# A change to a kernel

A Trainium2 kernel in Tile. Each change is traced through the code before it is run; then its result is given, and at the end why.

## The inputs

From the reference program:

~~~python
D_MODEL = 1024
BATCH = 1
SEQ = 1024
DEPTH = 2
A_HEADS = 4
A_DK = 128
A_DV = 128
CONV_K = 4
B_HEADS = 4
B_DK = 128
B_DV = 128
CHUNK = 64
C_HEADS = 16
C_KV_HEADS = 4
C_GROUP = C_HEADS // C_KV_HEADS
C_HD = 64
WINDOW = 128
ROPE_THETA = 10000.0
D_FF = 4 * D_MODEL
PLE_DIM = 256
EPS = 1e-6
N_EVEN = (DEPTH + 1) // 2
N_ODD = DEPTH // 2
A_QK = A_HEADS * A_DK
A_V = A_HEADS * A_DV
B_QK = B_HEADS * B_DK
B_V = B_HEADS * B_DV
A_CONV_CH = 2 * A_QK + A_V
A_COLS = 2 * A_QK + A_V + 2 * A_HEADS + A_V
B_COLS = 2 * B_QK + B_V + 2 * B_HEADS + B_V
IN_COLS = A_COLS + B_COLS
MIX_AB = A_V + B_V
C_Q = C_HEADS * C_HD
C_KV = C_KV_HEADS * C_HD
C_COLS = C_Q + 2 * C_KV
kernel_name = "hybrid_deltanet_mlstm_swa_trunk"
F32 = jnp.float32
_drawn_inputs = setup_inputs
def setup_inputs(seed: int = 0) -> dict:
    key = jax.random.key(seed)
    ks = jax.random.split(key, 24)
    nrm = jax.random.normal
    x = nrm(ks[0], (BATCH, SEQ, D_MODEL), F32)
    p = nrm(ks[1], (DEPTH, BATCH, SEQ, PLE_DIM), F32)
    positions = jnp.broadcast_to(jnp.arange(SEQ, dtype=jnp.int32), (BATCH, SEQ))
    norm_gains = 1.0 + 0.05 * nrm(ks[2], (DEPTH, 4, D_MODEL), F32)
    w_in_ab = nrm(ks[3], (N_EVEN, D_MODEL, IN_COLS), F32) * D_MODEL ** -0.5
    conv_a = nrm(ks[4], (N_EVEN, CONV_K, A_CONV_CH), F32) * CONV_K ** -0.5
    a_log = jnp.log(jax.random.uniform(ks[5], (N_EVEN, A_HEADS), F32, 1.0, 16.0))
    dt = jnp.exp(jax.random.uniform(ks[6], (N_EVEN, A_HEADS), F32, np.log(1e-3), np.log(1e-1)))
    dt_bias = dt + jnp.log(-jnp.expm1(-dt))
    norm_a = 1.0 + 0.05 * nrm(ks[7], (N_EVEN, A_DV), F32)
    i_bias_b = 0.1 * nrm(ks[8], (N_EVEN, B_HEADS), F32)
    f_bias_b = 3.0 + 0.5 * nrm(ks[9], (N_EVEN, B_HEADS), F32)
    norm_b = 1.0 + 0.05 * nrm(ks[10], (N_EVEN, B_HEADS, B_DV), F32)
    w_out_ab = nrm(ks[11], (N_EVEN, MIX_AB, D_MODEL), F32) * MIX_AB ** -0.5
    w_qkv_c = nrm(ks[12], (N_ODD, D_MODEL, C_COLS), F32) * D_MODEL ** -0.5
    b_qkv_c = 0.02 * nrm(ks[13], (N_ODD, C_COLS), F32)
    sinks_c = nrm(ks[14], (N_ODD, C_HEADS), F32)
    w_o_c = nrm(ks[15], (N_ODD, C_Q, D_MODEL), F32) * C_Q ** -0.5
    b_o_c = 0.02 * nrm(ks[16], (N_ODD, D_MODEL), F32)
    w_up = nrm(ks[17], (DEPTH, D_MODEL, D_FF), F32) * D_MODEL ** -0.5
    w_down = nrm(ks[18], (DEPTH, D_FF, D_MODEL), F32) * D_FF ** -0.5
    w_ple = nrm(ks[19], (DEPTH, PLE_DIM, D_MODEL), F32) * PLE_DIM ** -0.5
    w_ple_gate = nrm(ks[20], (DEPTH, D_MODEL, D_MODEL), F32) * D_MODEL ** -0.5
    return {"x": x, "p": p, "positions": positions, "norm_gains": norm_gains,
            "w_in_ab": w_in_ab, "conv_a": conv_a, "a_log": a_log, "dt_bias": dt_bias,
            "norm_a": norm_a, "i_bias_b": i_bias_b, "f_bias_b": f_bias_b, "norm_b": norm_b,
            "w_out_ab": w_out_ab, "w_qkv_c": w_qkv_c, "b_qkv_c": b_qkv_c, "sinks_c": sinks_c,
            "w_o_c": w_o_c, "b_o_c": b_o_c, "w_up": w_up, "w_down": w_down,
            "w_ple": w_ple, "w_ple_gate": w_ple_gate}
def setup_inputs(seed=0):
    import zlib
    import numpy as np
    out = dict(_drawn_inputs(seed))
    spreads = {}
    factors = {'i_bias_b': 8.0, 'sinks_c': 3.888}
    for name, (base, spread) in spreads.items():
        noise = np.random.default_rng([zlib.crc32(name.encode()), seed]).standard_normal(out[name].shape)
        drawn = base * np.exp(spread * noise) if base else spread * noise
        out[name] = __import__('jax').numpy.asarray(drawn.astype(out[name].dtype))
    for name, factor in factors.items():
        out[name] = (out[name] * factor).astype(out[name].dtype)
    return out
~~~

## The kernel

This version passes the check below. Parts that the changes do not touch are left out, as marked.

~~~python
from contextlib import ExitStack
import numpy as np
import concourse.bass as bass
import concourse.tile as tile
from concourse import mybir
from concourse._compat import with_exitstack
F32 = mybir.dt.float32
F32R = mybir.dt.float32r
I32 = mybir.dt.int32
AF = mybir.ActivationFunctionType
ALU = mybir.AluOpType
AX = mybir.AxisListType
PSUM = bass.MemoryType.PSUM
DRAM = bass.MemoryType.DRAM
P = 128
T = 1024
D = 1024
KT = D // P
HT = 512
NC = T // P
# ... lines 21 to 32 left out
G_CONV = 64
G_NA = 112
G_NB = 113
G_BQKV = 117
G_BO = 127
G_N = 135
R_GB = 0
R_ALOG = 16
# ... lines 41 to 46 stand in the diff
        nc = self.nc
        self.cp = ctx.enter_context(tc.tile_pool(name="cp", bufs=1))
# ... lines 49 to 55 stand in the diff
        self.par = cp.tile([P, G_N], F32, name="par")
        nc.sync.dma_start(out=self.par, in_=io["par"])
        self.row = cp.tile([P, R_N], F32, name="row")
        nc.sync.dma_start(out=self.row, in_=io["row"].partition_broadcast(P))
        self.ident = self.cst[:, C_ID:C_ID + P]
# ... lines 61 to 64 left out
        self.pw_dram = self.dp.tile([2, 2, KT, P, HT], F32, name="pw_dram")
        self.mix_dram = self.dp.tile([KT, P, T], F32, name="mix_dram")
    def gain(self, layer, j, k):
        c = G_GAIN + (layer * 4 + j) * KT + k
# ... lines 69 to 78 stand in the diff
        raw = self.wp.tile([P, n, P], F32, tag="wraw", name=name + "r", bufs=2)
        nc.sync.dma_start(out=raw, in_=src)
        hi = pool.tile([P, n, P], F32R, tag=tag + "h", name=name + "h")
        lo = pool.tile([P, n, P], F32R, tag=tag + "l", name=name + "l")
        nc.scalar.copy(hi, raw)
        nc.gpsimd.tensor_tensor(lo, raw, hi.bitcast(F32), ALU.subtract)
        return hi, lo
    def mm3(self, ps, w, a, n=KT):
        mm = self.nc.tensor.matmul
        for k in range(n):
            mm(ps, w[0][:, k, :], a[0][:, k, :], start=k == 0, stop=False)
            mm(ps, w[0][:, k, :], a[1][:, k, :], start=False, stop=False)
# ... lines 91 to 101 stand in the diff
        nc.vector.tensor_tensor(u, u, xh, ALU.mult)
        nc.vector.scalar_tensor_tensor(y, u, 1.5, y, ALU.add, ALU.mult)
        return y
    def sumsq(self, pool, srcs, name):
# ... lines 106 to 112 stand in the diff
                nc.vector.tensor_copy(s, q)
# ... lines 114 to 116 left out
    def split(self, hi, lo, x):
        self.nc.scalar.copy(hi, x)
        self.nc.vector.tensor_tensor(lo, x, hi.bitcast(F32), ALU.subtract)
    def prenorm(self, pool, srcs, layer, j, name):
        nc = self.nc
# ... lines 122 to 128 stand in the diff
    def postnorm(self, pool, acc, s, layer, j, old, name, keep):
        nc = self.nc
# ... lines 131 to 161 stand in the diff
        t = pool.tile([P, n], F32, tag="rsqt", name=name + "t", bufs=2)
# ... lines 163 to 169 left out
    def gates(self, pool, hn):
        nc = self.nc
        raw = self.wp.tile([P, KT, P], F32, tag="wraw", name="wgr", bufs=2)
# ... lines 173 to 178 left out
        tiny = self.cp
        grow = pool.tile([16, T], F32, tag="pre", name="grow", bufs=3)
        for h in range(2):
# ... lines 182 to 188 stand in the diff
        gb = self.row[:, R_GB:R_GB + 16]
        nc.vector.tensor_tensor(gt, gp[:, 0:128].rearrange("p (c j) -> p c j", j=16),
# ... lines 191 to 199 left out
        nc.scalar.activation(ex, ex, AF.Exp, scale=-1.0)
        s = tiny.tile([P, NC, 8], F32, name="g_s")
        s2 = tiny.tile([P, NC, 8], F32, name="g_s2")
# ... lines 203 to 220 left out
        rows = []
# ... lines 222 to 228 stand in the diff
            rows.append(r)
# ... lines 230 to 244 stand in the diff
        nc.vector.tensor_copy(last, lps[:, 0:96].rearrange("p (c j) -> p c j", j=12))
# ... lines 246 to 254 left out
        tt = nc.vector.tensor_tensor
# ... lines 256 to 262 left out
        tt(eo[:, 5], eo[:, 4], mprev, ALU.add)
        tt(eo[:, 4], eo[:, 4], w, ALU.add)
        nc.vector.tensor_scalar(eo[:, 6], M, -1.0, None, ALU.mult)
# ... lines 266 to 272 stand in the diff
        self.brow = self.dp.tile([4, 4, T], F32, name="brow_d")
# ... lines 274 to 280 left out
    def proj(self, blk, hn, name):
        w = self.wsplit(self.io["w_in"][blk], "w", name)
        out = []
        for h in range(2):
            ps = self.mmps(f"{name}{h}")
            self.mm3(ps, w, hn[h])
            out.append(ps)
# ... lines 288 to 294 stand in the diff
        nc.sync.dma_start(out=eb, in_=self.brow[kind + 1, hd:hd + 1, :].partition_broadcast(P))
# ... lines 296 to 300 left out
    def conv_silu(self, pool, out, ps, ch, name):
# ... lines 302 to 307 left out
        for j in (2, 1, 0):
            s = 3 - j
            nc.vector.scalar_tensor_tensor(out[:, s:], x[:, :T - s], w[j], out[:, s:], ALU.mult, ALU.add)
# ... lines 311 to 335 stand in the diff
        tt = nc.vector.tensor_tensor
        scr = self.dp.tile([2, 4, NC, 32, 32], F32, tag="scr", name=name + "scr", bufs=2)
# ... lines 338 to 344 stand in the diff
        nc.gpsimd.memset(Yd.rearrange("p i j -> p (i j)")[:, 0:1024:33], 1.0)
        tmp = pool.tile([32, 256], F32, tag="tmpd", name=name + "tmp", bufs=1)
        for j in range(31, 0, -1):
            n = 32 - j
            t = tmp[:, 0:j * n].rearrange("p (i m) -> p i m", m=n)
            tt(t, Dn[:, 0:j, j:j + 1].to_broadcast([32, j, n]), Yd[:, j:j + 1, j:32].to_broadcast([32, j, n]),
# ... lines 351 to 368 stand in the diff
            for c in range(NC):
                mm(wv[e, c, :], N[a, c, e], X[a, c, a], start=True, stop=True)
# ... lines 371 to 382 stand in the diff
            for c in range(NC):
                mm(yv[a, c, :], w1[e, c, :], Y[e, c, e], start=True, stop=True)
        for b in (0, 64):
# ... lines 386 to 425 stand in the diff
                                     accum_out=ss[:, 0, h * 4 + c:h * 4 + c + 1])
            cs = slice(h * 4, h * 4 + 4)
            tt(kd[:, cs, :], ps.rearrange("p (c d) -> p c d", d=P), self.bc(g["eGd"][:, cs, hd:hd + 1]), ALU.mult)
        for h, ps in enumerate(self.transposes(kq[:, 1, :], n + "qt")):
# ... lines 430 to 433 left out
        rs = self.rsqrt_small(pool, ss.rearrange("p a c -> p (a c)"), 16, n + "rs")
        rk, rq = rs[:, 0:8], rs[:, 8:16]
        dd = pool.tile([P, NC], F32, tag="dd", name=n + "dd", bufs=2)
        ik = pool.tile([P, NC, 1], F32, tag="ik", name=n + "ik", bufs=2)
        tt(dd, rk, rk, ALU.mult)
        tt(dd, dd, g["beta"][:, :, hd], ALU.mult)
# ... lines 440 to 452 stand in the diff
                mm(pv[:, j], kq[:, 0, c * P:(c + 1) * P], kq[:, :, c * P:(c + 1) * P], start=True, stop=True)
            for j in range(2):
                c = 2 * i + j
                stt(N[:, c, :], pv[:, j, 0, :], dd[:, c:c + 1], E[:, c, :], ALU.mult, ALU.mult)
# ... lines 457 to 487 stand in the diff
            nc.scalar.copy(osb[:, c, :], p4[:, 0:P])
            nc.scalar.activation(junk, p4[:, 0:P], AF.Square, accum_out=sso[:, c:c + 1])
# ... lines 490 to 492 left out
        tt(q2, rqs, rqs, ALU.mult)
        tt(q2, q2, sso, ALU.mult)
        nc.vector.tensor_scalar(q2, q2, 1.0 / P, EPS, ALU.mult, ALU.add)
# ... lines 496 to 509 stand in the diff
                nc.scalar.activation(dst[:, h * HT:(h + 1) * HT], ps, AF.Copy, scale=s)
        gate = pool.tile([P, T], F32, tag="gate", name=n + "gate", bufs=2)
# ... lines 512 to 528 stand in the diff
                   start=True, stop=True)
# ... lines 530 to 551 stand in the diff
            nc.scalar.copy(osb[:, c, :], p4[:, 0:P])
            nc.scalar.activation(junk, p4[:, 0:P], AF.Square, accum_out=sso[:, c:c + 1])
            nc.vector.tensor_copy(den[:, c:c + 1], p4[:, P:P + 1])
# ... lines 555 to 564 left out
        tt(rho, rho, q2, ALU.mult)
# ... lines 566 to 571 stand in the diff
                x = n0.tile([P, KT, HT], F32, tag="x", name=f"x{h}", bufs=2)
                for k in range(0, KT, 2):
# ... lines 574 to 591 stand in the diff
        for h in range(2):
            acc = self.accp.tile([P, KT, HT], F32, tag="acc", name=f"mix{layer}{h}")
            s = None
            for c in range(KT):
# ... lines 596 to 607 stand in the diff
                    nc.vector.tensor_copy(s, q)
# ... lines 609 to 611 left out
            res.append(self.prenorm(self.tp, [acc[:, k, :] for k in range(KT)], layer, 2, f"mn{layer}{h}"))
        return res
    def mlp(self, layer, hn):
# ... lines 615 to 621 stand in the diff
                      for i in range(G)]
                for h in range(2):
                    hid = []
                    for i in range(G):
# ... lines 626 to 632 stand in the diff
                        hl = mp.tile([P, HT], F32R, tag="hl", name="hl" + n, bufs=4)
                        self.split(hh, hl, r)
                        hid.append((hh, hl))
                    if f0 == 0:
                        acc[h] = self.accp.tile([P, KT, HT], F32, tag="acc", name=f"ff{layer}{h}")
# ... lines 638 to 651 left out
    def ple(self, layer, acc):
        nc = self.nc
        res = []
# ... lines 655 to 663 left out
        for h in range(2):
            a = acc[h]
            for c in range(KT):
                n = f"{layer}{h}{c}"
# ... lines 668 to 676 stand in the diff
                if layer == 1:
                    nc.sync.dma_start(out=self.io["out"][h, :, c, :], in_=a[:, c, :])
# ... lines 679 to 682 left out
    def rope_tables(self, pool):
        nc = self.nc
        stt = nc.vector.scalar_tensor_tensor
        ts = nc.vector.tensor_scalar
        sin = pool.tile([P, T], F32, tag="sin", name="sin", bufs=1)
        cos = pool.tile([P, T], F32, tag="cos", name="cos", bufs=1)
# ... lines 689 to 695 stand in the diff
            ts(a, a, self.cst[:, C_FREQ:C_FREQ + 1], None, ALU.mult)
            ts(n, a, 1.0 / (2.0 * np.pi), magic, ALU.mult, ALU.add)
            ts(n, n, magic, None, ALU.subtract)
# ... lines 699 to 717 left out
    def mixer_c(self, hn):
        nc, tc = self.nc, self.tc
        mm = nc.tensor.matmul
        tt = nc.vector.tensor_tensor
        res = []
        with tc.tile_pool(name="att", bufs=1) as pool:
            sin, cos = self.rope_tables(pool)
            kT, vt = {}, {}
            for h in range(2):
                sl = slice(h * HT, (h + 1) * HT)
                def roped(blk, dst, name):
# ... lines 729 to 736 stand in the diff
                    tt(dst, x, cos[:, sl], ALU.mult)
                    nc.gpsimd.tensor_tensor(xs, xs, sin[:, sl], ALU.mult)
                    tt(dst, dst, xs, ALU.add)
                for kt in range(2):
                    kT[h, kt] = pool.tile([P, HT], F32, tag=f"kT{kt}", name=f"kT{h}{kt}", bufs=2)
                    roped(8 + kt, kT[h, kt], f"k{h}{kt}")
                wv = [self.wsplit(self.io["w_qkv"][10 + i], "w", f"wv{h}{i}") for i in range(2)]
                vt[h] = pool.tile([P, 4, 256], F32, tag="vt", name=f"vt{h}", bufs=2)
# ... lines 745 to 756 left out
                qh = self.accp.tile([P, KT, HT], F32, tag="acc", name=f"qT{h}")
                for kt in range(2):
                    qT = [qh[:, kt * 4 + i, :] for i in range(4)]
                    for i in range(4):
# ... lines 761 to 767 stand in the diff
                        pv = po.rearrange("p (i t) -> p i t", i=4)
                        nc.scalar.copy(oh[:, kt * 4:kt * 4 + 4, js], pv)
                        tt(ol[:, kt * 4:kt * 4 + 4, js], pv, oh[:, kt * 4:kt * 4 + 4, js].bitcast(F32), ALU.subtract)
        return res
    def attend(self, pool, qT, kT, vt, h, kt, kv, j, po):
        nc = self.nc
        mm = nc.tensor.matmul
        n = f"{kt}{kv}{j}"
        jl = j % 4
        rows = slice(kv * 64, kv * 64 + 64)
# ... lines 778 to 788 stand in the diff
                for b, (bh, bj) in enumerate(blocks):
# ... lines 790 to 801 left out
        nm = pool.tile([P, 4], F32, tag="nm", name="nm" + n, bufs=2)
# ... lines 803 to 810 left out
        nc.gpsimd.tensor_tensor(sc[:, :, c0:], sc[:, :, c0:],
                                den.rearrange("p (i o) -> p i o", o=1).to_broadcast([P, 4, 256 - c0]), ALU.mult)
# ... lines 813 to 819 stand in the diff
                nc.scalar.copy(pt[:, b, :], tp)
            else:
                nc.vector.tensor_copy(pt[:, b, :], tp)
        vs = slice((2 * kt + kv) * 64, (2 * kt + kv) * 64 + 64)
        for b, (bh, bj) in enumerate(blocks):
            mm(po[rows, :], vt[bh][:, bj, vs], pt[:, b, :], start=b == 0, stop=b == ns - 1)
    def run(self):
# ... lines 827 to 840 stand in the diff
        hn = self.out_proj(ao, io["w_o"], 1, [self.h_dram[0, 1, h] for h in range(2)],
                           self.par[:, G_BO:G_BO + KT])
# ... lines 843 to 865 left out
def pack(x, p, positions, norm_gains, w_in_ab, conv_a, a_log, dt_bias, norm_a, i_bias_b, f_bias_b, norm_b,
         w_out_ab, w_qkv_c, b_qkv_c, sinks_c, w_o_c, b_o_c, w_up, w_down, w_ple, w_ple_gate):
    def act(a):
        d = a.shape[1]
        return a.T.reshape(d // P, P, 2, HT).transpose(2, 1, 0, 3)
# ... lines 871 to 874 left out
    for hd in range(4):
        order += [hd * P, 512 + hd * P, 1024 + hd * P, 1544 + hd * P]
    for hd in range(4):
# ... lines 878 to 881 left out
    for kt in range(2):
# ... lines 883 to 889 left out
    par = np.concatenate([
        cols(norm_gains.reshape(-1)),
        conv_a[0].T.reshape(12, P, 4).transpose(1, 0, 2).reshape(P, 48),
        cols(norm_a[0]), cols(norm_b[0].reshape(-1)),
        cols(b_qkv_c[0][qkv_cols[:1280]]), cols(b_o_c[0]),
    ], 1)
    row = np.concatenate([zeros4, dt_bias[0], i_bias_b[0], f_bias_b[0], a_log[0], sinks_c[0],
# ... lines 897 to 903 stand in the diff
# ... lines 904 to 917 left out
    io = {k: nc.dram_tensor(k, v.shape, mybir.dt.from_np(v.dtype), kind="ExternalInput").ap()
          for k, v in arrays.items()}
# ... lines 920 to 925 left out
~~~

## The check

Each version is built for the chip and then run in the instruction-level simulator with its race detector on. The run must end, and the outputs must be finite and agree with the reference within bounds. A version can fail by a data race, a semaphore race, a deadlock, NaN or inf, wrong values, a read of memory that it has not written, or a refusal by the build. The simulator fills memory that was never written with NaN and refuses most reads of bytes that still belong to an earlier tile. Tile gives a tile its slot at its first write; tiles of one tag take their slots in the order in which the code first writes them, while other ready work may be reordered; a deadlock over slots is found when the kernel is built.

## Change 1, to the kernel above

~~~diff
--- before.py
+++ after.py
@@ -41,6 +41,7 @@
 R_SINK = 20
 R_BV = 36
 R_N = 292
+PSUM_BUFS = {"mm": 3, "s1": 2, "s2": 2, "s3": 1}
 class Trunk:
     def __init__(self, ctx, tc, io):
         self.ctx, self.tc, self.nc, self.io = ctx, tc, tc.nc, io
@@ -49,7 +50,7 @@
         self.bigp = ctx.enter_context(tc.tile_pool(name="bigp", bufs=4))
         self.wp = ctx.enter_context(tc.tile_pool(name="wp", bufs=3))
         self.dp = ctx.enter_context(tc.tile_pool(name="dp", bufs=1, space=DRAM))
-        self.ps = ctx.enter_context(tc.tile_pool(name="ps", bufs=4, space=PSUM))
+        self.ps = ctx.enter_context(tc.tile_pool(name="ps", bufs=2, space=PSUM))
         cp = self.cp
         self.cst = cp.tile([P, C_N], F32, name="cst")
         nc.sync.dma_start(out=self.cst, in_=io["cst"])
@@ -69,10 +70,10 @@
         return self.par[:, c:c + 1]
     def big(self, name):
         return self.bigp.tile([P, KT, HT], F32R, tag="big", name=name)
+    def psum(self, tag, name):
+        return self.ps.tile([P, HT], F32, tag=tag, name=name, bufs=PSUM_BUFS[tag])
     def mmps(self, name):
-        return self.ps.tile([P, HT], F32, tag="mm", name=name)
-    def smps(self, name):
-        return self.ps.tile([P, HT], F32, tag="sm", name=name)
+        return self.psum("mm", name)
     def wsplit(self, src, tag, name, pool=None, n=KT):
         nc = self.nc
         pool = pool or self.wp
@@ -91,11 +92,11 @@
             mm(ps, w[1][:, k, :], a[0][:, k, :], start=False, stop=k == n - 1)
     def rstd(self, pool, s, name):
         nc = self.nc
-        ps = self.smps(name + "ps")
+        ps = self.psum("s3", name + "ps")
         nc.tensor.matmul(ps, self.ones, s, start=True, stop=True)
         y = pool.tile([P, HT], F32, tag="rstd", name=name + "y", bufs=2)
-        xh = pool.tile([P, HT], F32, tag="t2", name=name + "x")
-        u = pool.tile([P, HT], F32, tag="t2", name=name + "u")
+        xh = pool.tile([P, HT], F32, tag="nt", name=name + "x")
+        u = pool.tile([P, HT], F32, tag="nt", name=name + "u")
         nc.scalar.activation(y, ps, AF.Abs_reciprocal_sqrt, bias=self.epsc, scale=1.0 / D)
         nc.vector.tensor_scalar(xh, ps, -0.5 / D, -0.5 * EPS, ALU.mult, ALU.add)
         nc.vector.tensor_tensor(u, y, y, ALU.mult)
@@ -106,7 +107,7 @@
         nc = self.nc
         s = None
         for k, x in enumerate(srcs):
-            q = pool.tile([P, HT], F32, tag="t2", name=f"{name}q{k}")
+            q = pool.tile([P, HT], F32, tag="nt", name=f"{name}q{k}")
             nc.scalar.activation(q, x, AF.Square)
             if s is None:
                 s = pool.tile([P, HT], F32, tag="ssq", name=f"{name}s", bufs=2)
@@ -122,7 +123,7 @@
         y = self.rstd(pool, self.sumsq(pool, srcs, name), name)
         hi, lo = self.big(name + "h"), self.big(name + "l")
         for k, x in enumerate(srcs):
-            t = pool.tile([P, HT], F32, tag="t2", name=f"{name}t{k}")
+            t = pool.tile([P, HT], F32, tag="nt", name=f"{name}t{k}")
             nc.vector.scalar_tensor_tensor(t, x, self.gain(layer, j, k), y, ALU.mult, ALU.mult)
             self.split(hi[:, k, :], lo[:, k, :], t)
         return hi, lo
@@ -131,31 +132,28 @@
         y = self.rstd(pool, s, name)
         for k in range(KT):
             x = acc[:, k, :]
-            h = pool.tile([P, HT], F32, tag="t2", name=f"{name}o{k}")
+            h = pool.tile([P, HT], F32, tag="nt", name=f"{name}o{k}")
             nc.sync.dma_start(out=h, in_=old[:, k, :])
             nc.vector.scalar_tensor_tensor(x, x, self.gain(layer, j, k), y, ALU.mult, ALU.mult)
             (nc.gpsimd if k % 2 else nc.vector).tensor_tensor(x, x, h, ALU.add)
         if keep is not None:
             nc.sync.dma_start(out=keep, in_=acc)
-    def ple_in(self, pool, layer):
-        nc = self.nc
-        pr = pool.tile([P, 2, T], F32, tag="pin", name=f"pin{layer}", bufs=1)
-        nc.sync.dma_start(out=pr, in_=self.io["pT"][layer])
-        ph = pool.tile([P, 2, T], F32R, tag="pinh", name=f"pinh{layer}", bufs=1)
-        pl = pool.tile([P, 2, T], F32R, tag="pinl", name=f"pinl{layer}", bufs=1)
-        nc.scalar.copy(ph, pr)
-        nc.gpsimd.tensor_tensor(pl, pr, ph.bitcast(F32), ALU.subtract)
-        for q in range(2):
-            w = self.wsplit(self.io["w_ple"][layer, q], "w", f"wple{layer}{q}")
-            wv = [x.rearrange("p (k c) m -> p k c m", k=2) for x in w]
-            for c in range(4):
-                for h in range(2):
-                    ps = self.mmps(f"pw{layer}{q}{c}{h}")
-                    sl = slice(h * HT, h * HT + HT)
-                    self.mm3(ps, [x[:, :, c, :] for x in wv], [ph[:, :, sl], pl[:, :, sl]], n=2)
-                    t = pool.tile([P, HT], F32, tag="pwo", name=f"pwo{layer}{q}{c}{h}", bufs=2)
-                    nc.scalar.activation(t, ps, AF.Copy, scale=0.5)
-                    nc.sync.dma_start(out=self.pw_dram[layer, h, q * 4 + c], in_=t)
+    def ple_in(self, layer):
+        nc = self.nc
+        for h in range(2):
+            pv = [x.rearrange("p (k c) m -> p k (c m)", k=2)
+                  for x in self.wsplit(self.io["pT"][layer, h], "w", f"pin{layer}{h}")]
+            for q in range(2):
+                w = self.wsplit(self.io["w_ple"][layer, q], "w", f"wple{layer}{h}{q}")
+                wv = [x.rearrange("p (k c) m -> p k c m", k=2) for x in w]
+                for c2 in range(2):
+                    t = self.wp.tile([P, 2, HT], F32, tag="wraw", name=f"pwo{layer}{q}{c2}{h}", bufs=2)
+                    for i in range(2):
+                        ps = self.mmps(f"pw{layer}{q}{c2}{i}{h}")
+                        self.mm3(ps, [x[:, :, 2 * c2 + i, :] for x in wv], pv, n=2)
+                        nc.scalar.activation(t[:, i, :], ps, AF.Copy, scale=0.5)
+                    c = q * 4 + c2 * 2
+                    nc.sync.dma_start(out=self.pw_dram[layer, h, c:c + 2].rearrange("c p t -> p c t"), in_=t)
     def rsqrt_small(self, pool, x, n, name):
         nc = self.nc
         y = pool.tile([P, n], F32, tag="rsq", name=name + "y", bufs=3)
@@ -182,7 +180,7 @@
             ps = self.mmps(f"gps{h}")
             self.mm3(ps, (hi, lo), hn[h])
             nc.scalar.copy(grow[:, h * HT:(h + 1) * HT], ps[0:16, :])
-        gp = self.smps("gp")
+        gp = self.psum("s1", "gp")
         for c in range(NC):
             nc.tensor.transpose(gp[:, c * 16:(c + 1) * 16], grow[:, c * P:(c + 1) * P], self.ident[0:16, 0:16])
         gt = tiny.tile([P, NC, 16], F32, name="gt")
@@ -222,7 +220,7 @@
         for nm, src in (("f", gf[:, :, 4:8]), ("i", gt[:, :, 8:12])):
             r = pool.tile([4, T], F32, tag="pre", name=f"row_{nm}", bufs=3)
             for h in range(2):
-                rp = self.smps(f"rp_{nm}{h}")
+                rp = self.psum("s1", f"rp_{nm}{h}")
                 for c in range(4):
                     nc.tensor.transpose(rp[0:4, c * P:(c + 1) * P], src[:, h * 4 + c, :], self.ident)
                 nc.scalar.copy(r[:, h * HT:(h + 1) * HT], rp[0:4, :])
@@ -230,15 +228,15 @@
         m = pool.tile([4, T], F32, tag="th", name="row_m", bufs=1)
         nc.vector.tensor_tensor_scan(m, rows[0], rows[1], 0.0, ALU.add, ALU.max)
         gbm = tiny.tile([P, NC, 12], F32, name="gbm")
-        cps = self.smps("cps")
+        cps = self.psum("s1", "cps")
         nc.tensor.matmul(cps[:, 0:64], self.cst[:, C_TRI:C_TRI + P], gf.rearrange("p c j -> p (c j)"),
                          start=True, stop=True)
         nc.vector.tensor_copy(gbm[:, :, 0:8], cps[:, 0:64].rearrange("p (c j) -> p c j", j=8))
-        mp = self.smps("mp")
+        mp = self.psum("s1", "mp")
         for c in range(NC):
             nc.tensor.transpose(mp[:, c * 4:(c + 1) * 4], m[:, c * P:(c + 1) * P], self.ident[0:4, 0:4])
         nc.vector.tensor_copy(gbm[:, :, 8:12], mp[:, 0:32].rearrange("p (c j) -> p c j", j=4))
-        lps = self.smps("lps")
+        lps = self.psum("s1", "lps")
         nc.tensor.matmul(lps[:, 0:96], self.cst[:, C_SEL:C_SEL + P], gbm.rearrange("p c j -> p (c j)"),
                          start=True, stop=True)
         last = tiny.tile([P, NC, 12], F32, name="g_last")
@@ -266,7 +264,7 @@
         nc.scalar.activation(eo, eo, AF.Exp)
         for i, x in enumerate((G, eo[:, 0], u, eo[:, 3])):
             nc.vector.tensor_copy(br[:, i], x.rearrange("p c j -> p j c"))
-        bp = self.smps("bp")
+        bp = self.psum("s1", "bp")
         nc.tensor.transpose(bp[:, 0:P], br.rearrange("p a j c -> p (a j c)"), self.ident)
         brow = tiny.tile([P, P], F32, name="g_brow")
         nc.vector.tensor_copy(brow, bp[:, 0:P])
@@ -288,7 +286,7 @@
         return out
     def decay(self, pool, kind, col, hd, name):
         nc = self.nc
-        e = pool.tile([P, NC, P], F32, tag="E", name=name + "E", bufs=2)
+        e = pool.tile([P, NC, P], F32, tag="E" + name[0], name=name + "E")
         nc.sync.dma_start(out=e.rearrange("p c t -> p (c t)"),
                           in_=self.brow[kind, hd:hd + 1, :].partition_broadcast(P))
         eb = pool.tile([P, T], F32, tag="pre", name=name + "eb", bufs=3)
@@ -311,25 +309,22 @@
         th = pool.tile([P, T], F32, tag="th", name=name + "th", bufs=1)
         nc.scalar.activation(th, out, AF.Tanh)
         nc.vector.scalar_tensor_tensor(out, th, 1.0, out, ALU.add, ALU.mult)
-    def transposes(self, src, name):
-        res = []
+    def transposes(self, src, name, tag="s1"):
         for h in range(2):
-            ps = self.smps(f"{name}{h}")
-            for c in range(4):
-                nc_ = h * 4 + c
-                self.nc.tensor.transpose(ps[:, c * P:(c + 1) * P], src[:, nc_ * P:(nc_ + 1) * P], self.ident)
-            res.append(ps)
-        return res
+            ps = self.psum(tag, f"{name}{h}")
+            for i in range(4):
+                c = h * 4 + i
+                self.nc.tensor.transpose(ps[:, i * P:(i + 1) * P], src[:, c * P:(c + 1) * P], self.ident)
+            yield ps
     @staticmethod
     def bc(x, n=P):
         return x.to_broadcast([P, x.shape[1], n])
     def finish(self, pool, osb, rho, gate, gcol, hd, name):
         nc = self.nc
         nc.gpsimd.tensor_tensor(osb, osb, self.bc(rho.rearrange("p (c o) -> p c o", o=1)), ALU.mult)
-        tp = self.transposes(osb.rearrange("p c d -> p (c d)"), name + "ot")
-        for h in range(2):
+        for h, tp in enumerate(self.transposes(osb.rearrange("p c d -> p (c d)"), name + "ot", "s2")):
             sl = slice(h * HT, (h + 1) * HT)
-            nc.vector.scalar_tensor_tensor(gate[:, sl], tp[h], gcol, gate[:, sl], ALU.mult, ALU.mult)
+            nc.vector.scalar_tensor_tensor(gate[:, sl], tp, gcol, gate[:, sl], ALU.mult, ALU.mult)
         nc.sync.dma_start(out=self.mix_dram[hd], in_=gate)
     def tri_inverse(self, pool, N, name):
         nc = self.nc
@@ -338,7 +333,7 @@
         for b in range(4):
             sl = slice(32 * b, 32 * b + 32)
             nc.sync.dma_start(out=scr[0, b].rearrange("c i j -> i c j"), in_=N[sl, :, sl])
-        Dn = pool.tile([32, 32, 32], F32, tag="Dn", name=name + "D", bufs=1)
+        Dn = pool.tile([32, 32, 32], F32, tag="th", name=name + "D")
         nc.sync.dma_start(out=Dn, in_=scr[0].rearrange("b c i j -> (b c) i j"))
         Yd = pool.tile([32, 32, 32], F32, tag="Yd", name=name + "Yd", bufs=1)
         nc.gpsimd.memset(Yd, 0.0)
@@ -351,18 +346,17 @@
                ALU.mult)
             tt(Yd[:, 0:j, j:32], Yd[:, 0:j, j:32], t, ALU.subtract)
         nc.sync.dma_start(out=scr[1].rearrange("b c i j -> (b c) i j"), in_=Yd)
-        Y = pool.tile([P, NC, P], F32, tag="Y", name=name + "Y", bufs=2)
+        Y = pool.tile([P, NC, P], F32, tag="Y", name=name + "Y")
         nc.gpsimd.memset(Y, 0.0)
         for b in range(4):
             sl = slice(32 * b, 32 * b + 32)
             nc.sync.dma_start(out=Y[sl, :, sl], in_=scr[1, b].rearrange("c i j -> i c j"))
-        tp = self.transposes(Y.rearrange("p c t -> p (c t)"), name + "yt")
-        X = pool.tile([P, NC, P], F32, tag="osb", name=name + "X", bufs=1)
-        for h in range(2):
-            nc.scalar.copy(X[:, h * 4:h * 4 + 4, :], tp[h].rearrange("p (c t) -> p c t", t=P))
+        X = pool.tile([P, NC, P], F32, tag="osbA", name=name + "X")
+        for h, tp in enumerate(self.transposes(Y.rearrange("p c t -> p (c t)"), name + "yt")):
+            nc.scalar.copy(X[:, h * 4:h * 4 + 4, :], tp.rearrange("p (c t) -> p c t", t=P))
         mm = nc.tensor.matmul
         w1 = pool.tile([P, NC, 32], F32, tag="w1", name=name + "w1", bufs=1)
-        wp = self.smps(name + "wp")
+        wp = self.psum("s1", name + "wp")
         wv = wp[:, 0:256].rearrange("p (c j) -> p c j", j=32)
         for b in (0, 64):
             a, e = slice(b, b + 32), slice(b + 32, b + 64)
@@ -371,12 +365,12 @@
         for b in (0, 64):
             e = slice(b + 32, b + 64)
             nc.scalar.copy(w1[e], wv[e])
-        xp = self.smps(name + "xp")
+        xp = self.psum("s1", name + "xp")
         xv = xp[:, 0:256].rearrange("p (c j) -> p c j", j=32)
         for c in range(NC):
             mm(xv[32:64, c, :], Y[32:64, c, 32:64], w1[32:64, c, :], start=True, stop=True)
         nc.scalar.mul(X[32:64, :, 0:32], xv[32:64], -1.0)
-        yp = self.smps(name + "yp")
+        yp = self.psum("s1", name + "yp")
         yv = yp[:, 0:256].rearrange("p (c j) -> p c j", j=32)
         for b in (0, 64):
             a, e = slice(b, b + 32), slice(b + 32, b + 64)
@@ -386,40 +380,33 @@
             a, e = slice(b, b + 32), slice(b + 32, b + 64)
             nc.scalar.mul(Y[a, :, e], yv[a], -1.0)
         lo, hi = slice(0, 64), slice(64, 128)
-        w2p = self.smps(name + "w2p")
+        w2p = self.psum("s1", name + "w2p")
         w2v = w2p.rearrange("p (c j) -> p c j", j=64)
         for c in range(NC):
             mm(w2v[hi, c, :], N[lo, c, hi], X[lo, c, lo], start=True, stop=True)
         w2 = pool.tile([P, NC, 64], F32, tag="w2", name=name + "w2", bufs=1)
         nc.scalar.copy(w2[hi], w2v[hi])
-        y2p = self.smps(name + "y2p")
+        y2p = self.psum("s1", name + "y2p")
         y2v = y2p.rearrange("p (c j) -> p c j", j=64)
         for c in range(NC):
             mm(y2v[lo, c, :], w2[hi, c, :], Y[hi, c, hi], start=True, stop=True)
         nc.scalar.mul(Y[lo, :, hi], y2v[lo], -1.0)
         return Y
-    def head_a(self, pool, hd, hn):
+    def head_a_in(self, pool, hd, hn):
         nc, g = self.nc, self.g
         n = f"a{hd}"
         mm = nc.tensor.matmul
         tt = nc.vector.tensor_tensor
         stt = nc.vector.scalar_tensor_tensor
-        kq = pool.tile([P, 2, T], F32, tag="kq", name=n + "kq", bufs=2)
+        kq = pool.tile([P, 2, T], F32, tag="kqA", name=n + "kq", bufs=2)
         vT = pool.tile([P, T], F32, tag="pre", name=n + "vT", bufs=3)
         self.conv_silu(pool, kq[:, 0, :], self.proj(hd * 4 + 1, hn, n + "k"), 4 + hd, n + "k")
         self.conv_silu(pool, kq[:, 1, :], self.proj(hd * 4, hn, n + "q"), hd, n + "q")
         self.conv_silu(pool, vT, self.proj(hd * 4 + 2, hn, n + "v"), 8 + hd, n + "v")
-        zp = self.proj(hd * 4 + 3, hn, n + "z")
-        gate = pool.tile([P, T], F32, tag="gate", name=n + "gate", bufs=2)
-        for h in range(2):
-            nc.scalar.activation(gate[:, h * HT:(h + 1) * HT], zp[h], AF.Copy, scale=0.5)
-        th = pool.tile([P, T], F32, tag="th", name=n + "zth", bufs=1)
-        nc.scalar.activation(th, gate, AF.Tanh)
-        stt(gate, th, 1.0, gate, ALU.add, ALU.mult)
         E, eb = self.decay(pool, 0, g["negG"], hd, n)
         ss = pool.tile([P, 2, NC], F32, tag="ss", name=n + "ss", bufs=2)
-        junk = pool.tile([P, P], F32, tag="junk", name=n + "junk", bufs=1)
-        kd = pool.tile([P, NC, P], F32, tag="kt", name=n + "kd", bufs=2)
+        junk = self.junk
+        kd = pool.tile([P, NC, P], F32, tag="ktA", name=n + "kd")
         for h, ps in enumerate(self.transposes(kq[:, 0, :], n + "kt")):
             for c in range(4):
                 nc.scalar.activation(junk, ps[:, c * P:(c + 1) * P], AF.Square,
@@ -440,13 +427,13 @@
         tt(ik[:, :, 0], rk, ss[:, 0, :], ALU.mult)
         rqs = pool.tile([P, NC], F32, tag="rqs", name=n + "rqs", bufs=2)
         nc.vector.tensor_scalar(rqs, rq, P ** -0.5, None, ALU.mult)
-        vs = pool.tile([P, NC, P], F32, tag="vt", name=n + "vs", bufs=2)
+        vs = pool.tile([P, NC, P], F32, tag="vtA", name=n + "vs")
         for h, ps in enumerate(self.transposes(vT, n + "vt")):
             cs = slice(h * 4, h * 4 + 4)
             tt(vs[:, cs, :], ps.rearrange("p (c d) -> p c d", d=P), self.bc(ik[:, cs, :]), ALU.mult)
         N = pool.tile([P, NC, P], F32, tag="N", name=n + "N", bufs=1)
         for i in range(4):
-            ps = self.smps(f"{n}kk{i}")
+            ps = self.psum("s1", f"{n}kk{i}")
             pv = ps.rearrange("p (c a t) -> p c a t", c=2, a=2)
             for j in range(2):
                 c = 2 * i + j
@@ -457,31 +444,51 @@
             tt(E[:, 2 * i:2 * i + 2, :], E[:, 2 * i:2 * i + 2, :], pv[:, :, 1, :], ALU.mult)
         nc.gpsimd.tensor_tensor(kq[:, 1, :], kq[:, 1, :], eb, ALU.mult)
         Y = self.tri_inverse(pool, N, n)
-        osb = pool.tile([P, NC, P], F32, tag="osb", name=n + "osb", bufs=1)
+        return dict(kq=kq, dd=dd, rqs=rqs, vs=vs, kd=kd, E=E, Y=Y)
+    def head_a_gate(self, pool, hd, hn):
+        nc = self.nc
+        n = f"a{hd}"
+        zp = self.proj(hd * 4 + 3, hn, n + "z")
+        gate = pool.tile([P, T], F32, tag="gate", name=n + "gate", bufs=2)
+        for h in range(2):
+            nc.scalar.activation(gate[:, h * HT:(h + 1) * HT], zp[h], AF.Copy, scale=0.5)
+        th = pool.tile([P, T], F32, tag="th", name=n + "zth", bufs=1)
+        nc.scalar.activation(th, gate, AF.Tanh)
+        nc.vector.scalar_tensor_tensor(gate, th, 1.0, gate, ALU.add, ALU.mult)
+        return gate
+    def head_a_out(self, pool, hd, st, gate):
+        nc, g = self.nc, self.g
+        n = f"a{hd}"
+        mm = nc.tensor.matmul
+        tt = nc.vector.tensor_tensor
+        stt = nc.vector.scalar_tensor_tensor
+        kq, dd, rqs, vs, kd, E, Y = (st[k] for k in ("kq", "dd", "rqs", "vs", "kd", "E", "Y"))
+        junk = self.junk
+        osb = pool.tile([P, NC, P], F32, tag="osbA", name=n + "osb")
         sso = pool.tile([P, NC], F32, tag="sso", name=n + "sso", bufs=2)
         S = None
         for c in range(NC):
             cs = slice(c * P, (c + 1) * P)
             r = vs[:, c, :]
             if S is not None:
-                p1 = self.smps(f"{n}p{c}")
+                p1 = self.psum("s2", f"{n}p{c}")
                 mm(p1[:, 0:P], kq[:, 0, cs], S, start=True, stop=True)
                 rt = pool.tile([P, P], F32, tag="r", name=f"{n}r{c}", bufs=2)
                 stt(rt, p1[:, 0:P], g["negeG"][:, c, hd:hd + 1], r, ALU.mult, ALU.add)
                 r = rt
-            p2 = self.smps(f"{n}u{c}")
+            p2 = self.psum("s2", f"{n}u{c}")
             mm(p2[:, 0:P], Y[:, c, :], r, start=True, stop=True)
             vh = pool.tile([P, P], F32, tag="vh", name=f"{n}vh{c}", bufs=2)
             nc.vector.tensor_scalar(vh, p2[:, 0:P], dd[:, c:c + 1], None, ALU.mult)
             if c < NC - 1:
-                p3 = self.smps(f"{n}s{c}")
+                p3 = self.psum("s2", f"{n}s{c}")
                 mm(p3[:, 0:P], kd[:, c, :], vh, start=True, stop=True)
                 Sn = pool.tile([P, P], F32, tag="S", name=f"{n}S{c}", bufs=3)
                 if S is None:
                     nc.vector.tensor_copy(Sn, p3[:, 0:P])
                 else:
                     stt(Sn, S, g["eGl"][:, c, hd:hd + 1], p3[:, 0:P], ALU.mult, ALU.add)
-            p4 = self.smps(f"{n}o{c}")
+            p4 = self.psum("s3", f"{n}o{c}")
             if S is not None:
                 mm(p4[:, 0:P], kq[:, 1, cs], S, start=True, stop=False)
             mm(p4[:, 0:P], E[:, c, :], vh, start=S is None, stop=True)
@@ -496,14 +503,11 @@
         rho = self.rsqrt_small(pool, q2, NC, n + "rho")
         tt(rho, rho, rqs, ALU.mult)
         self.finish(pool, osb, rho, gate, self.par[:, G_NA:G_NA + 1], hd, n)
-    def head_b(self, pool, hd, hn):
-        nc, g = self.nc, self.g
+    def head_b_in(self, pool, hd, hn):
+        nc = self.nc
         n = f"b{hd}"
-        mm = nc.tensor.matmul
-        tt = nc.vector.tensor_tensor
-        stt = nc.vector.scalar_tensor_tensor
         base = 16 + hd * 4
-        kq = pool.tile([P, 2, T], F32, tag="kq", name=n + "kq", bufs=2)
+        kq = pool.tile([P, 2, T], F32, tag="kqB", name=n + "kq")
         vT = pool.tile([P, T], F32, tag="pre", name=n + "vT", bufs=3)
         for dst, blk, s in ((kq[:, 0, :], 1, 1.0), (kq[:, 1, :], 0, P ** -0.5), (vT, 2, 1.0)):
             for h, ps in enumerate(self.proj(base + blk, hn, f"{n}{blk}")):
@@ -512,17 +516,25 @@
         for h, ps in enumerate(self.proj(base + 3, hn, n + "og")):
             nc.scalar.activation(gate[:, h * HT:(h + 1) * HT], ps, AF.Tanh, scale=0.5)
         nc.gpsimd.tensor_scalar(gate, gate, 1.0, 1.0, ALU.mult, ALU.add)
+        return kq, vT, gate
+    def head_b_out(self, pool, hd, st):
+        nc, g = self.nc, self.g
+        n = f"b{hd}"
+        mm = nc.tensor.matmul
+        tt = nc.vector.tensor_tensor
+        stt = nc.vector.scalar_tensor_tensor
+        kq, vT, gate = st
         E, eb = self.decay(pool, 2, g["w"], hd, n)
-        kw = pool.tile([P, NC, P], F32, tag="kt", name=n + "kw", bufs=2)
-        for h, ps in enumerate(self.transposes(kq[:, 0, :], n + "kt")):
+        kw = pool.tile([P, NC, P], F32, tag="ktB", name=n + "kw")
+        for h, ps in enumerate(self.transposes(kq[:, 0, :], n + "kt", "s2")):
             cs = slice(h * 4, h * 4 + 4)
             tt(kw[:, cs, :], ps.rearrange("p (c d) -> p c d", d=P), self.bc(g["kws"][:, cs, hd:hd + 1]), ALU.mult)
-        ve = pool.tile([P, NC, P + 1], F32, tag="vt", name=n + "ve", bufs=2)
+        ve = pool.tile([P, NC, P + 1], F32, tag="vtB", name=n + "ve")
         nc.gpsimd.memset(ve[:, :, P:P + 1], 1.0)
-        for h, ps in enumerate(self.transposes(vT, n + "vt")):
+        for h, ps in enumerate(self.transposes(vT, n + "vt", "s2")):
             nc.scalar.copy(ve[:, h * 4:h * 4 + 4, 0:P], ps.rearrange("p (c d) -> p c d", d=P))
         for i in range(2):
-            ps = self.smps(f"{n}kk{i}")
+            ps = self.psum("s2", f"{n}kk{i}")
             for j in range(4):
                 c = 4 * i + j
                 mm(ps[:, j * P:(j + 1) * P], kq[:, 0, c * P:(c + 1) * P], kq[:, 1, c * P:(c + 1) * P],
@@ -530,22 +542,22 @@
             ev = E[:, 4 * i:4 * i + 4, :]
             tt(ev, ev, ps.rearrange("p (c t) -> p c t", t=P), ALU.mult)
         nc.gpsimd.tensor_tensor(kq[:, 1, :], kq[:, 1, :], eb, ALU.mult)
-        osb = pool.tile([P, NC, P], F32, tag="osb", name=n + "osb", bufs=1)
+        osb = pool.tile([P, NC, P], F32, tag="osbB", name=n + "osb")
         sso = pool.tile([P, NC], F32, tag="sso", name=n + "sso", bufs=2)
         den = pool.tile([P, NC], F32, tag="den", name=n + "den", bufs=2)
-        junk = pool.tile([P, P], F32, tag="junk", name=n + "junk", bufs=1)
+        junk = self.junk
         S = None
         for c in range(NC):
             cs = slice(c * P, (c + 1) * P)
             if c < NC - 1:
-                p3 = self.smps(f"{n}s{c}")
+                p3 = self.psum("s2", f"{n}s{c}")
                 mm(p3[:, 0:P + 1], kw[:, c, :], ve[:, c, :], start=True, stop=True)
                 Sn = pool.tile([P, P + 1], F32, tag="S", name=f"{n}S{c}", bufs=3)
                 if S is None:
                     nc.vector.tensor_copy(Sn, p3[:, 0:P + 1])
                 else:
                     stt(Sn, S, g["sc"][:, c, hd:hd + 1], p3[:, 0:P + 1], ALU.mult, ALU.add)
-            p4 = self.smps(f"{n}o{c}")
+            p4 = self.psum("s3", f"{n}o{c}")
             if S is not None:
                 mm(p4[:, 0:P + 1], kq[:, 1, cs], S, start=True, stop=False)
             mm(p4[:, 0:P + 1], E[:, c, :], ve[:, c, :], start=S is None, stop=True)
@@ -566,6 +578,10 @@
         self.finish(pool, osb, rho, gate, self.nb[:, hd:hd + 1], 4 + hd, n)
     def mixer_ab(self):
         nc, tc = self.nc, self.tc
+        self.cw = self.cp.tile([P, 48], F32, name="cw")
+        nc.vector.tensor_scalar(self.cw, self.par[:, G_CONV:G_CONV + 48], 0.5, None, ALU.mult)
+        self.nb = self.cp.tile([P, 4], F32, name="nb")
+        nc.vector.tensor_scalar(self.nb, self.par[:, G_NB:G_NB + 4], 0.5, None, ALU.mult)
         with tc.tile_pool(name="n0", bufs=4) as n0:
             xt = []
             for h in range(2):
@@ -574,18 +590,20 @@
                     nc.sync.dma_start(out=x[:, k:k + 2, :], in_=self.io["xT"][h, :, k:k + 2, :])
                 xt.append(x)
             hn = [self.prenorm(n0, [xt[h][:, k, :] for k in range(KT)], 0, 0, f"hn0{h}") for h in range(2)]
-            for layer in range(2):
-                self.ple_in(n0, layer)
-        self.cw = self.cp.tile([P, 48], F32, name="cw")
-        nc.vector.tensor_scalar(self.cw, self.par[:, G_CONV:G_CONV + 48], 0.5, None, ALU.mult)
-        self.nb = self.cp.tile([P, 4], F32, name="nb")
-        nc.vector.tensor_scalar(self.nb, self.par[:, G_NB:G_NB + 4], 0.5, None, ALU.mult)
+        self.ple_in(0)
         with tc.tile_pool(name="ab", bufs=1) as pool:
+            self.junk = pool.tile([P, P], F32, name="junk")
             self.gates(pool, hn)
-            for hd in range(4):
-                self.head_a(pool, hd, hn)
-            for hd in range(4):
-                self.head_b(pool, hd, hn)
+            a = [None] * 4
+            for i in range(5):
+                if i < 4:
+                    a[i] = self.head_a_in(pool, i, hn)
+                if i > 0:
+                    b = self.head_b_in(pool, i - 1, hn)
+                    self.head_b_out(pool, i - 1, b)
+                    gate = self.head_a_gate(pool, i - 1, hn)
+                    self.head_a_out(pool, i - 1, a[i - 1], gate)
+        self.ple_in(1)
     def out_proj(self, src, w, layer, old, bias):
         nc = self.nc
         res = []
@@ -596,12 +614,11 @@
                 wt = self.wsplit(w[c], "w", f"wo{layer}{h}{c}")
                 ps = self.mmps(f"mo{layer}{h}{c}")
                 self.mm3(ps, wt, src[h])
-                b = 0.0 if bias is None else bias[:, c:c + 1]
                 if bias is None:
                     nc.scalar.copy(acc[:, c, :], ps)
                 else:
-                    nc.scalar.activation(acc[:, c, :], ps, AF.Identity, bias=b)
-                q = self.tp.tile([P, HT], F32, tag="t2", name=f"moq{layer}{h}{c}")
+                    nc.scalar.activation(acc[:, c, :], ps, AF.Identity, bias=bias[:, c:c + 1])
+                q = self.tp.tile([P, HT], F32, tag="sq", name=f"moq{layer}{h}{c}", bufs=3)
                 nc.scalar.activation(q, acc[:, c, :], AF.Square)
                 if s is None:
                     s = self.tp.tile([P, HT], F32, tag="ssq", name=f"mos{layer}{h}", bufs=2)
@@ -615,7 +632,7 @@
         nc, tc = self.nc, self.tc
         acc = [None, None]
         G = 2
-        with tc.tile_pool(name=f"mlp{layer}", bufs=4) as mp:
+        with tc.tile_pool(name=f"mlp{layer}", bufs=3) as mp:
             for f0 in range(0, NFF, G):
                 up = [self.wsplit(self.io["w_up"][layer, f0 + i], "w", f"wu{layer}{f0 + i}") for i in range(G)]
                 dn = [self.wsplit(self.io["w_down"][layer, f0 + i], "wd", f"wd{layer}{f0 + i}", pool=mp)
@@ -626,7 +643,7 @@
                         n = f"{layer}_{f0 + i}_{h}"
                         ps = self.mmps("up" + n)
                         self.mm3(ps, up[i], hn[h])
-                        r = self.tp.tile([P, HT], F32, tag="t2", name="r" + n)
+                        r = mp.tile([P, HT], F32, tag="r", name="r" + n, bufs=2)
                         nc.scalar.activation(r, ps, AF.Relu)
                         nc.vector.tensor_tensor(r, r, r, ALU.mult)
                         hh = mp.tile([P, HT], F32R, tag="hh", name="hh" + n, bufs=4)
@@ -668,9 +685,9 @@
                 w = self.wsplit(self.io["w_gate"][layer, c], "w", "wg" + n)
                 ps = self.mmps("pg" + n)
                 self.mm3(ps, w, res[h])
-                th = self.tp.tile([P, HT], F32, tag="t2", name="pth" + n)
+                th = self.tp.tile([P, HT], F32, tag="sq", name="pth" + n, bufs=3)
                 nc.scalar.activation(th, ps, AF.Tanh, scale=0.5)
-                pw = self.tp.tile([P, HT], F32, tag="t2", name="ppw" + n)
+                pw = self.tp.tile([P, HT], F32, tag="sq", name="ppw" + n, bufs=3)
                 nc.sync.dma_start(out=pw, in_=self.pw_dram[layer, h, c])
                 nc.vector.scalar_tensor_tensor(th, th, 1.0, pw, ALU.add, ALU.mult)
                 nc.vector.tensor_tensor(a[:, c, :], a[:, c, :], th, ALU.add)
@@ -689,7 +706,7 @@
         magic = 12582912.0
         for h in range(2):
             sl = slice(h * HT, (h + 1) * HT)
-            t2 = lambda nm, dt=F32: self.tp.tile([P, HT], dt, tag="t2", name=f"rp_{nm}{h}")
+            t2 = lambda nm, dt=F32: self.tp.tile([P, HT], dt, tag="nt", name=f"rp_{nm}{h}")
             pi, a, n, nh = t2("i", I32), t2("a"), t2("n"), t2("m")
             nc.sync.dma_start(out=pi, in_=self.io["pos"][:, sl].partition_broadcast(P))
             nc.vector.tensor_copy(a, pi)
@@ -729,8 +746,8 @@
                     w = self.wsplit(self.io["w_qkv"][blk], "w", "wq" + name)
                     ps = self.mmps("pq" + name)
                     self.mm3(ps, w, hn[h])
-                    x = self.tp.tile([P, HT], F32, tag="t2", name="rx" + name)
-                    xs = self.tp.tile([P, HT], F32, tag="t2", name="rs" + name)
+                    x = self.tp.tile([P, HT], F32, tag="sq", name="rx" + name, bufs=3)
+                    xs = self.tp.tile([P, HT], F32, tag="sq", name="rs" + name, bufs=3)
                     nc.scalar.activation(x, ps, AF.Identity, bias=self.par[:, G_BQKV + blk:G_BQKV + blk + 1])
                     for b in range(4):
                         nc.sync.dma_start(out=xs[32 * b:32 * b + 32, :], in_=x[32 * (b ^ 1):32 * (b ^ 1) + 32, :])
@@ -761,7 +778,7 @@
                         roped(kt * 4 + i, qT[i], f"q{h}{kt}{i}")
                     for jl in range(4):
                         j = h * 4 + jl
-                        po = self.smps(f"po{j}{kt}")
+                        po = self.psum("s3", f"po{j}{kt}")
                         for kv in range(2):
                             self.attend(pool, qT, kT, vt, h, kt, kv, j, po)
                         js = slice(jl * P, (jl + 1) * P)
@@ -778,11 +795,11 @@
         ns = 1 if j == 0 else 2
         c0 = P * (2 - ns)
         blocks = [(jj // 4, jj % 4) for jj in range(j + 1 - ns, j + 1)]
-        sc = pool.tile([P, 4, 256], F32, tag="sc", name="sc" + n, bufs=2)
+        sc = pool.tile([P, 4, 256], F32, tag="sc", name="sc" + n, bufs=3)
         band = self.cst[:, C_BAND:C_BAND + 256]
         mx = pool.tile([P, 4], F32, tag="mx", name="mx" + n, bufs=2)
         for i2 in range(2):
-            ps = self.smps(f"ps{n}{i2}")
+            ps = self.psum("s1", f"ps{n}{i2}")
             pv = ps.rearrange("p (i s) -> p i s", i=2)
             for i in range(2):
                 q = qT[2 * i2 + i][rows, jl * P:(jl + 1) * P]
@@ -813,7 +830,7 @@
         pt = pool.tile([P, 2, HT], F32, tag="pt", name="pt" + n, bufs=2)
         for b, (bh, bj) in enumerate(blocks):
             lo = c0 + b * P
-            tp = self.smps(f"tp{n}{b}")
+            tp = self.psum("s2", f"tp{n}{b}")
             for i in range(4):
                 nc.tensor.transpose(tp[:, i * P:(i + 1) * P], sc[:, i, lo:lo + P], self.ident)
             if b:
@@ -827,14 +844,13 @@
         nc, tc, io = self.nc, self.tc, self.io
         self.mixer_ab()
         self.accp = self.ctx.enter_context(tc.tile_pool(name="accp", bufs=2))
-        self.tp = self.ctx.enter_context(tc.tile_pool(name="tp", bufs=6))
+        self.tp = self.ctx.enter_context(tc.tile_pool(name="tp", bufs=5))
         mix = [(self.big(f"mxh{h}"), self.big(f"mxl{h}")) for h in range(2)]
-        with tc.tile_pool(name="mxp", bufs=3) as mxp:
-            for k in range(KT):
-                r = mxp.tile([P, T], F32, tag="mr", name=f"mr{k}")
-                nc.sync.dma_start(out=r, in_=self.mix_dram[k])
-                for h in range(2):
-                    self.split(mix[h][0][:, k, :], mix[h][1][:, k, :], r[:, h * HT:(h + 1) * HT])
+        for k in range(KT):
+            r = self.wp.tile([P, T], F32, tag="wraw", name=f"mr{k}", bufs=2)
+            nc.sync.dma_start(out=r, in_=self.mix_dram[k])
+            for h in range(2):
+                self.split(mix[h][0][:, k, :], mix[h][1][:, k, :], r[:, h * HT:(h + 1) * HT])
         hn = self.out_proj(mix, io["w_ab"], 0, [io["xT"][h] for h in range(2)], None)
         hn = self.ple(0, self.mlp(0, hn))
         ao = self.mixer_c(hn)
@@ -897,7 +913,7 @@
                           b_qkv_c[0][1280:1536]])[None]
     return {
         "xT": act(x[0]),
-        "pT": np.stack([p[l, 0].T.reshape(2, P, T).transpose(1, 0, 2) for l in range(2)]),
+        "pT": np.stack([act(p[l, 0]).reshape(2, P, KT, P) for l in range(2)]),
         "pos": positions.reshape(1, T),
         "cst": _constants(), "par": par, "row": row,
         "w_in": w_in_b, "w_g": w_g,
~~~

### Trace

1. Hunks in order.
- PSUM_BUFS: mm 3, s1 2, s2 2, s3 1. `smps` is replaced by `psum(tag, name)`.
- rstd, sumsq, prenorm and postnorm: tag t2 becomes nt, and rstd's PSUM becomes s3.
- `ple_in`: no pool of its own; uses wraw/w, with pT repacked in `pack`.
- gates: small PSUM tiles move to s1.
- `decay`: tag "E"+name[0], bufs dropped.
- `transposes` becomes a generator with a tag; finish uses s2.
- `tri_inverse`: Dn in th, Y with no bufs, X in osbA.
- head_a is split into in, gate and out; tags kqA (2), ktA, vtA, osbA.
- head_b is split; tags kqB, ktB, vtB, osbB; PSUM s2/s3.
- mixer_ab: a skewed loop, shared `self.junk`.
- out_proj, mlp, ple, rope, attend, run: tags sq/nt/r, bufs 3 and 5, mxp removed.

2. PSUM space. Each tile is [128, 512] fp32 = 2 KiB = one bank, and 3+2+2+1 = 8 banks. That fits exactly.

3. `ple_in` layout. `act` gives [2, P, KT, HT], and slice l,h holds PLE_DIM = 256, so act's KT axis there is 2: [2, P, 2, 512]. `.reshape(2, P, KT, P)` turns 2×512 into 8×128, and `"p (k c) m -> p k (c m)"` with k=2 restores [P, 2, 512]. The values match. The output t [P,2,HT] is 4 KiB, the same as a wraw tile [P,8,128]. The DRAM side `pw_dram[layer,h,c:c+2]` rearranged to p c t matches it. This closes.

4. Generator order. Each `yield ps` is consumed before the next tile's writers are traced. With s1 at 2 slots, one tile at a time is enough. `enumerate` works on it. No fault.

5. `self.junk`: allocated in `ab` before the heads, written by ScalarE only in the printed lines (Square outputs). Its contents are not read. `cw` and `nb` move earlier and depend only on `par`. Both close.

6. Buffer counts in the skewed loop. The pool is `tc.tile_pool(name="ab", bufs=1)`. Trip i=0 runs head_a_in(0). Trip i=1 runs head_a_in(1), head_b_in(0), head_b_out(0), head_a_gate(0), head_a_out(0). State carried from head_a_in(0) to head_a_out(0) is `dict(kq=kq, dd=dd, rqs=rqs, vs=vs, kd=kd, E=E, Y=Y)`. Slots: kqA 2, rqs 2, dd 2; but `tag="ktA"`, `tag="vtA"`, `tag="Y"` and tag "Ea" name no bufs, so they have 1 each. Question: can a1's tiles wait for a0's readers without stopping them?

7. For ktA alone: kd(a1)'s first write waits for release of kd(a0), whose last reader is `mm(p3[:, 0:P], kd[:, c, :], vh...)` at c=6 in head_a_out(0). That instruction comes later in the code but could be scheduled ahead, because other ready work may be reordered. One slot per tag is therefore not by itself a cycle. What head_a_out(0) needs has to be followed.

8. Tag osbA, one slot. Code order of first writes: X(a0), X(a1), osb(a0), X(a2), osb(a1), and so on. X is written in tri_inverse by `nc.scalar.copy(X[:, h * 4:h * 4 + 4, :], ...)`; osb(a0) is first written by `nc.scalar.copy(osb[:, c, :], p4[:, 0:P])` at c=0 of head_a_out(0). X(a0) is freed when tri_inverse(a0) ends, and the next in order for the slot is X(a1), not osb(a0).

9. What X(a1) needs: transposes of Y(a1). Y(a1)'s first write is `nc.gpsimd.memset(Y, 0.0)` into the one Y slot, held by Y(a0). The last reader of Y(a0) is `mm(p2[:, 0:P], Y[:, c, :], r...)` at c=7 in head_a_out(0).

10. Can head_a_out(0) reach c=7 before osb(a0) is written? At c=0, p2, vh0, p3 and p4 run; p4(0) sits in s3, which has 1 slot, and its reader `nc.scalar.copy(osb[:, c, :], p4...)` is blocked by step 8. p4(1) cannot get the bank. vh has 2 slots: vh0 frees after p4(0)'s matmul, vh1 is kept by p4(1)'s matmul, vh2 takes vh0's slot, and vh3 needs vh1's. So S stops at c=3, and p2 at c=7 never runs. Y(a0) is not released.

11. The cycle: osb(a0) waits for X(a1), X(a1) for Y(a1), Y(a1) for the end of Y(a0), Y(a0) for p2(7), and p2(7) for vh3, p4(1), p4(0)'s evacuation and osb(a0). Reordering does not break it, because the order within tag osbA is fixed.

12. A further knot: kd(a1) is blocked by kd(a0), so the two s1 banks stay with a1's "kt" transposes. The "qt" transposes then cannot start. E(a1) is likewise held by E(a0), read at p4(7), and N(a1) reads E(a1), so Dn(a1) in th (1 slot) stalls. `th` for a0's gate comes after it in tag order. These point the same way without being needed.

13. b0: its tags Eb, ktB, vtB and osbB are separate; `pre` has 3 slots, of which vT(a1) and eb(a1) keep two, leaving one for vT(b0) and then eb(b0). Its progress does not help, since osbA's holder order is unaffected.

14. Later hunks. The mlp `r` tile has 2 slots, and r is released after split. sq has 3 slots with at most two live at once in ple and roped. run's wraw use of [P,T] is 4 KiB. `attend` takes s1 for scores, s2 for tp and s3 for po, with no inversion: po is opened before and drained after. Nothing here fails earlier.

15. Weighing: banks, shapes and names close. The one-slot osbA shared by X and osb, crossed with one-slot Y under the skewed order, gives a wait cycle on every schedule, and it should be met in the build's slot allocation. An SBUF overflow could only be judged with left-out tiles. The forecast is a deadlock.

Verdict before the run: it deadlocks (chance of passing: 4 in 100).

### Result

The version deadlocked.

~~~text
DeadlockException: Deadlock detected!
Tile a1Y_1463 (needed by I-1464, InstMemset from kernel.py::350) is waiting for a slot of tag 'Y' of pool 'ab' (bufs=1); all of that tag's slots are held by a0Y_987.
Tile b1ve_2915 (needed by I-2916, InstMemset from kernel.py::533) is waiting for a slot of tag 'vtB' of pool 'ab' (bufs=1); all of that tag's slots are held by b0ve_1814.
Tile a1E_1276 (needed by I-1277, InstDMACopy from kernel.py::290) is waiting for a slot of tag 'Ea' of pool 'ab' (bufs=1); all of that tag's slots are held by a0E_800.
Tile b1E_2889 (needed by I-2890, InstDMACopy from kernel.py::290) is waiting for a slot of tag 'Eb' of pool 'ab' (bufs=1); all of that tag's slots are held by b0E_1788.
Tile a2Yd_2497 (needed by I-2498, InstMemset from kernel.py::339) is waiting for a slot of tag 'Yd' of pool 'ab' (bufs=1); all of that tag's slots are held by a1Yd_1396.
Tile a1qt0_1311 (needed by I-1312, InstMatmult from kernel.py::317) is waiting for a slot of tag 's1' of pool 'ps' (bufs=2); all of that tag's slots are held by a1kt0_1291, a1kt1_1301.
Tile a1kd_1290 (needed by I-1300, InstTensorTensor from kernel.py::415) is waiting for a slot of tag 'ktA' of pool 'ab' (bufs=1); all of that tag's slots are held by a0kd_814.
Tile b0S3_1875 (needed by I-1876, InstTensorScalarPtr from kernel.py::559) is waiting for a slot of tag 'S' of pool 'ab' (bufs=3); all of that tag's slots are held by b0S0_1846, b0S1_1855, b0S2_1865.
Tile b0s5_1893 (needed by I-1894, InstMatmult from kernel.py::554) is waiting for a slot of tag 's2' of pool 'ps' (bufs=2); all of that tag's slots are held by b0s3_1873, b0s4_1883.
Tile b0o1_1857 (needed by I-1858, InstMatmult from kernel.py::562) is waiting for a slot of tag 's3' of pool 'ps' (bufs=1); all of that tag's slots are held by b0o0_1848.
Tile a2kq_2177 (needed by I-2238, InstTensorScalarPtr from kernel.py::305) is waiting for a slot of tag 'kqA' of pool 'ab' (bufs=2); all of that tag's slots are held by a0kq_600, a1kq_1076.
[cut]
~~~

## Trying a fix

Steps 9 and 11 found it: `a1Y_1463` waits for the one slot held by `a0Y_987`; `a1kd_1290` and `a1E_1276` wait likewise on `a0kd_814` and `a0E_800`. The repair must trace `head_a_out(i)` before `head_a_in(i + 1)`, which needs no SBUF; the message is cut.

~~~diff
--- before.py
+++ after.py
@@ -595,13 +595,10 @@
             self.junk = pool.tile([P, P], F32, name="junk")
             self.gates(pool, hn)
-            a = [None] * 4
-            for i in range(5):
-                if i < 4:
-                    a[i] = self.head_a_in(pool, i, hn)
-                if i > 0:
-                    b = self.head_b_in(pool, i - 1, hn)
-                    self.head_b_out(pool, i - 1, b)
-                    gate = self.head_a_gate(pool, i - 1, hn)
-                    self.head_a_out(pool, i - 1, a[i - 1], gate)
+            for i in range(4):
+                a = self.head_a_in(pool, i, hn)
+                b = self.head_b_in(pool, i, hn)
+                self.head_b_out(pool, i, b)
+                gate = self.head_a_gate(pool, i, hn)
+                self.head_a_out(pool, i, a, gate)
         self.ple_in(1)
     def out_proj(self, src, w, layer, old, bias):
~~~

Each A head now ends before the next claims `Y`, `Ea`, `ktA`, `vtA` or `osbA`, so one slot each suffices. The B head between uses its own big tags, and shared `junk` writes no longer wait on a later head. `gate` needs two slots and has two. No tile is added. The risk left is slot counts in left-out lines, which the run has not yet tested in full. Chance of passing: 85 in 100.

The patched version passed the check.

The run confirms that the new loop order lets every slot be given and the SBUF total fit; the patched version was not run on a chip. It cures the fault for the check, with more order than needed: the next head's projections and convolutions also lost their place ahead, and the skew is given up. "must trace" is too strong, since second slots could also serve, space allowing. "its own big tags" is false of `gate` and `pre`, which both heads share. "`gate` needs two slots" is false too: in the new order the B head's gate is last read in `head_b_out(i)`, which is traced before `head_a_gate(i)` writes the A head's, so one slot would do.

## Why change 1 failed

The rule is the stated slot order: a one-slot tag passes on in the order of first writes, so nothing that the holder's last reader waits for may itself wait for that slot. Here a1's Y, E and kd wait for a0's, whose last readers stand in `head_a_out(0)`, and that call's osb must follow a1's X in osbA, which needs a1's Y.

A second knot of the same loop runs through PSUM and scratch. While the multiplies into a1's kd wait, a1kt0 and a1kt1 keep both s1 banks, and a1qt0 gets none. Its readers, by the use of `ss` likely Square activations into the shared `self.junk`, cannot run. Likely b0's Square on p4, traced later and writing the same tile, must follow them, so b0o0 keeps the single s3 bank. `head_a_out(0)` uses s2, s3 and S after b0.

The kernel before the change ran each head to its end before the next, gave E, kt and vt two slots, and gave each head its own junk tile.

On a chip. The build stops while the instructions are being ordered, so no program exists and nothing reaches a chip.

The trace in hindsight. Steps 6 to 9 and 11 decided it: one slot each for a0's carried kd, vs, E and Y (kq, dd and rqs have two), released only in head_a_out(0). The osbA cycle follows from the printed code, though the shown message lines do not name osbA. Step 10 is false in "At c=0, p2, vh0, p3 and p4 run": s2 is held by b0s3 and b0s4 and s3 by b0o0, ahead of a0. Step 13 leaves b0 as progressing; it stalls with b0o0 unreleased. Step 5 closed junk on its contents not being read and missed the write order that it likely imposes. Step 12's knot, called not needed, is what the message prints. The patched version has neither the osbA cycle nor this knot.

To carry over. When a loop is skewed so that one head's preparation precedes the previous head's consumer, check that each carried tag has a second slot or that nothing the previous consumer waits for needs its one slot, and follow PSUM tags, shared SBUF tags such as osbA and scratch tiles such as `self.junk` through the new order of writes.
